# A change to a kernel

A Trainium2 kernel in Tile. Each change is traced through the code before it is run; then its result is given, and at the end why.

## The inputs

From the reference program:

~~~python
D_MODEL = 1024
BATCH = 1
SEQ = 512
DEPTH = 1
HEAD_DIM = 64
N_DIFF_HEADS = (D_MODEL // 2) // (2 * HEAD_DIM)
N_DIL_HEADS = (D_MODEL // 2) // HEAD_DIM
DIFF_WIDTH = N_DIFF_HEADS * 2 * HEAD_DIM
DIL_WIDTH = N_DIL_HEADS * HEAD_DIM
MIX_WIDTH = DIFF_WIDTH + DIL_WIDTH
D_FF = 256 * ((8 * D_MODEL // 3 + 255) // 256)
DILATED_CONFIGS = ((128, 1), (512, 4), (2048, 16))
NUM_BUCKETS = 32
MAX_DISTANCE = 2048
N_BIAS_COLS = 2 * N_DIFF_HEADS + N_DIL_HEADS
Q_BLOCK = 128
EPS = 1e-6
kernel_name = 'hybrid_diffattn_dilated_macaron'
_drawn_inputs = setup_inputs
def setup_inputs(seed: int = 0) -> dict:
    key = jax.random.key(seed)
    ks = jax.random.split(key, 20)
    f32 = jnp.float32
    nrm = lambda k, shape, scale: jax.random.normal(k, shape, f32) * scale
    gain = lambda k, shape: 1.0 + 0.05 * jax.random.normal(k, shape, f32)
    return {
        'x': jax.random.normal(ks[0], (BATCH, SEQ, D_MODEL), f32),
        'ffn1_norm': gain(ks[1], (DEPTH, D_MODEL)),
        'ffn1_w_gate': nrm(ks[2], (DEPTH, D_MODEL, D_FF), D_MODEL ** -0.5),
        'ffn1_w_up': nrm(ks[3], (DEPTH, D_MODEL, D_FF), D_MODEL ** -0.5),
        'ffn1_w_down': nrm(ks[4], (DEPTH, D_FF, D_MODEL), D_FF ** -0.5),
        'mix_norm': gain(ks[5], (DEPTH, D_MODEL)),
        'w_in': nrm(ks[6], (DEPTH, D_MODEL, 3 * MIX_WIDTH), D_MODEL ** -0.5),
        'lambda_q1': nrm(ks[7], (DEPTH, HEAD_DIM), 0.1),
        'lambda_k1': nrm(ks[8], (DEPTH, HEAD_DIM), 0.1),
        'lambda_q2': nrm(ks[9], (DEPTH, HEAD_DIM), 0.1),
        'lambda_k2': nrm(ks[10], (DEPTH, HEAD_DIM), 0.1),
        'subln_gain': gain(ks[11], (DEPTH, 2 * HEAD_DIM)),
        'w_out': nrm(ks[12], (DEPTH, MIX_WIDTH, D_MODEL), MIX_WIDTH ** -0.5),
        'ffn2_norm': gain(ks[13], (DEPTH, D_MODEL)),
        'ffn2_w_gate': nrm(ks[14], (DEPTH, D_MODEL, D_FF), D_MODEL ** -0.5),
        'ffn2_w_up': nrm(ks[15], (DEPTH, D_MODEL, D_FF), D_MODEL ** -0.5),
        'ffn2_w_down': nrm(ks[16], (DEPTH, D_FF, D_MODEL), D_FF ** -0.5),
        'rel_bias': nrm(ks[17], (NUM_BUCKETS, N_BIAS_COLS), 0.3),
        'final_norm': gain(ks[18], (D_MODEL,)),
    }
def setup_inputs(seed=0):
    import zlib
    import numpy as np
    out = dict(_drawn_inputs(seed))
    spreads = {}
    factors = {'lambda_k1': 25.056,
     'lambda_q2': 27.944,
     'lambda_k2': 42.028,
     'ffn2_norm': 3.125,
     'lambda_q1': 8.0,
     'mix_norm': 3.91}
    for name, (base, spread) in spreads.items():
        noise = np.random.default_rng([zlib.crc32(name.encode()), seed]).standard_normal(out[name].shape)
        drawn = base * np.exp(spread * noise) if base else spread * noise
        out[name] = __import__('jax').numpy.asarray(drawn.astype(out[name].dtype))
    for name, factor in factors.items():
        out[name] = (out[name] * factor).astype(out[name].dtype)
    return out
~~~

## The kernel

This version passes the check below. Parts that the changes do not touch are left out, as marked.

~~~python
import heapq
import math
from contextlib import ExitStack
import numpy as np
import concourse.bacc as _bacc
import concourse.bass as bass
import concourse.tile as _tile
from concourse import mybir
from concourse._compat import with_exitstack
from concourse.bass_utils import run_bass_kernel_spmd as _run
from concourse.masks import make_identity
F32 = mybir.dt.float32
# ... lines 13 to 17 left out
P = 128
S = 512
# ... lines 20 to 24 left out
NQ = S // P
# ... lines 26 to 45 left out
HS = S // 2
# ... lines 47 to 67 left out
def tile_macaron(ctx: ExitStack, tc, xs, xT, wf, wgu1, wst1, wd1, wdg1, wqk, wv, wo, wgu2, wst2, wd2,
                 wdg2, lams, relb, onehot, addc, out):
    nc = tc.nc
    V, A, G, T = nc.vector, nc.scalar, nc.gpsimd, nc.tensor
    ctx.enter_context(tc.manual_schedule(engines={mybir.EngineType.PE}))
    cp = ctx.enter_context(tc.tile_pool(name="cp", bufs=1))
    sl = ctx.enter_context(tc.tile_pool(name="sl", bufs=1))
    tp = ctx.enter_context(tc.tile_pool(name="tp", bufs=2))
    wp = ctx.enter_context(tc.tile_pool(name="wp", bufs=3))
    sp = ctx.enter_context(tc.tile_pool(name="sp", bufs=4))
    pp = ctx.enter_context(tc.tile_pool(name="pp", bufs=4, space=PSUM))
    dp = ctx.enter_context(tc.tile_pool(name="dp", bufs=1, space=DRAM))
    def slot(i, nm, dt=F32):
        return sl.tile([P, S], dt, tag=f"slot{i}", name=nm)
    def mm_bank(nm):
        return pp.tile([P, S], F32, tag="mm", name=nm, bufs=4)
    cp.tile([P, 96], F32, tag="pad", name="pad")
    xh = [cp.tile([P, S], F32R, tag=f"xh{k}", name=f"xh{k}") for k in range(KD)]
    xl = [cp.tile([P, S], F32R, tag=f"xl{k}", name=f"xl{k}") for k in range(KD)]
    sq = cp.tile([P, S], F32, tag="sq", name="sq")
    ones_m = cp.tile([P, P], F32, tag="ones", name="ones_m")
    ident = cp.tile([P, P], F32, tag="ident", name="ident")
    x = [None] + [cp.tile([P, S], F32, tag=f"x{k}", name=f"x{k}")[:] for k in range(1, KD)]
    x0 = sp.tile([P, S + 4 * KD + 1], F32, tag="x0", name="x0", bufs=1)
    sm = x0[:, S:]
    x[0] = x0[:, :S]
    w_all = wp.tile([P, 6 * PLACE], F32R, tag="w", name="w", bufs=1)
# ... lines 95 to 100 left out
        raw = wp.tile([P, 1024], F32, tag="raw", name=f"raw_{nm}")
# ... lines 102 to 107 left out
        raw, h, l = load_w(src, nm, n, shift)
        split_w(raw, h, l, 0, n)
        return h, l
    def mm3(po, wh, wl, mh, ml, first, last, on=False):
        T.matmul(po, wh, mh, start=first, stop=False, skip_group_check=on)
        T.matmul(po, wh, ml, start=False, stop=False, skip_group_check=on)
        T.matmul(po, wl, mh, start=False, stop=last, skip_group_check=on)
    def gain(norm, k):
        return sm[:, norm * KD + k:norm * KD + k + 1]
    def split_x(k, norm, h, l, both=False):
        g = gain(norm, k)
        if both:
            A.activation(h[:, :256], x[k][:, :256], AF.Copy, scale=g)
            V.tensor_scalar_mul(h[:, 256:], x[k][:, 256:], g)
        else:
            A.activation(h[:], x[k], AF.Copy, scale=g)
        V.scalar_tensor_tensor(l[:], x[k], g, h[:].bitcast(F32), op0=ALU.mult, op1=ALU.subtract)
    def early_x(nm):
        return ([slot(28 + k, f"eh{nm}{k}", F32R) for k in range(KD)],
                [slot(36 + k, f"el{nm}{k}", F32R) for k in range(KD)])
    def square_x(k):
        if k == 0:
            A.activation(sq[:], x[k], AF.Square)
        else:
            t = tp.tile([P, S], F32, tag="ob", name=f"sqt{k}")
            A.activation(t[:], x[k], AF.Square)
            G.tensor_tensor(sq[:], sq[:], t[:], op=ALU.add)
    def rsqrt_steps(v, n, nm):
        yi = sp.tile([P, n], I32, tag=f"yi{n}", name=f"yi_{nm}", bufs=2)
        t = sp.tile([P, n], F32, tag=f"yt{n}", name=f"yt_{nm}", bufs=2)
# ... lines 138 to 151 left out
    def rstd(nm, res):
        def means():
            ps = pp.tile([P, S], F32, tag="t" if nm == "n3" else "s", name=f"st_{nm}", bufs=2)
# ... lines 155 to 157 left out
            v = sp.tile([P, NQ], F32, tag="nv", name=f"nv_{nm}", bufs=1)
            V.tensor_scalar_add(v[:], ps[:, :NQ], EPS)
            y = rsqrt_small(v[:], NQ, nm)
            col = res["col"] = sp.tile([P, NQ], F32, tag="rcol", name=f"rcol_{nm}", bufs=1)
            V.tensor_copy(col[:], y)
            dg = res["dg"] = tp.tile([P, S], F32, tag="ptb", name=f"dg_{nm}")
            for i in range(NQ):
                V.tensor_scalar_mul(dg[:, i * P:(i + 1) * P], ident[:], col[:, i:i + 1])
        def spread():
            pb = pp.tile([P, S], F32, tag="s", name=f"bc_{nm}", bufs=2)
            T.matmul(pb[:], ones_m[:], res["dg"][:], start=True, stop=True)
            bc = res["bc"] = cp.tile([P, S], F32, tag="rbc", name=f"rbc_{nm}")
            V.tensor_copy(bc[:], pb[:])
        return means, spread
    def ffn(wgu, wst, wd, wdg, n0, n1, norm, early, res, nm, hooks, ended, first=None,
# ... lines 173 to 176 left out
        def activated(j, t):
            h = ah[j] = slot(j, f"ah{nm}{j}", F32R)
            l = al[j] = slot(JF + j, f"al{nm}{j}", F32R)
# ... lines 180 to 186 left out
        def gate(j, pg, pu):
            t1 = tp.tile([P, S], F32, tag="ptb", name=f"t1{nm}{j}")
            if j < n0:
# ... lines 190 to 192 left out
                t2 = tp.tile([P, S], F32, tag="ob", name=f"t2{nm}{j}")
# ... lines 194 to 199 left out
        def normed_x(p):
            for k in (2 * p, 2 * p + 1):
                n = slot(8 + k, f"nx{nm}{k}")
                nx.append(n)
# ... lines 204 to 207 left out
        def t_places():
            rows = [tp.tile([P, 5 * HS], F32R, tag=f"pr{p % 2}", name=f"tt{nm}{p}")
                    for p in range(4)]
            more = tp.tile([P, 12 * HS], F32R, tag="tx", name=f"tx{nm}", bufs=1)
            tl.extend(t[:, :4 * HS] for t in rows)
            th.extend(more[:, 4 * p * HS:4 * (p + 1) * HS] for p in range(3))
            th.append([t[:, 4 * HS:] for t in rows])
        def t_sums(p, i, q):
# ... lines 216 to 218 left out
            u0, u1 = slice(0, HS), slice(HS, S)
# ... lines 220 to 225 left out
        def t_casts(p, i):
            t = nx[2 * p + i]
            u0, u1 = slice(0, HS), slice(HS, S)
# ... lines 229 to 233 left out
        def t_rests(p, i):
# ... lines 235 to 238 left out
            else:
                for q in range(2):
                    V.tensor_tensor(tl[p][:, i * S + q * HS:i * S + (q + 1) * HS],
                                    t[:, q * HS:(q + 1) * HS],
                                    th[p][2 * i + q].bitcast(F32), op=ALU.subtract)
        left, right = slice(0, HS), slice(HS, S)
# ... lines 245 to 253 left out
        for o in (SEVEN[i] for i in (0, 3, 1, 2, 4, 5, 6)):
            for u in pair:
                begin.setdefault(u, len(ops))
                ops.append((u, o))
                starts.append(now)
                now += STEP
        for u in units[2:]:
            begin[u] = len(ops)
            seven = LAST_SEVEN if last is not None and u == units[-1] else SEVEN
            for o in (("p",),) if u[0] == "p" else seven:
                ops.append((u, o))
                starts.append(now)
                now += PLAIN_STEP if u[0] == "p" else STEP
        starts.append(now)
# ... lines 268 to 281 left out
        def weight_sums(u):
# ... lines 283 to 285 left out
            for i, (a, b) in enumerate(((a21, a22), (a11, a21))):
                t = slot(sum_slots(u)[i], f"s{2 * i + 1}{nm}{'_'.join(map(str, u))}")
                nc.sync.dma_start(t[:], a)
                nc.gpsimd.dma_start(t[:], b, accum_op=ALU.add)
                sums[u].append(t)
        def load_first():
            g[n1] = {r: slot(i, f"g{r}{nm}{n1}") for r, i in enumerate(FIRST_GATES)}
            for u in pair:
                raws[u] = [wp.tile([P, 1024], F32, tag="raw", name=f"raw0{nm}{u[0]}")]
                nc.sync.dma_start(raws[u][0][:], rows(u)[0])
        def load_ends():
            t = wp.tile([P, 1024], F32, tag="raw", name=f"raw1{nm}")
            for i, u in enumerate(pair):
                e = t[:, i * 512:(i + 1) * 512]
                nc.sync.dma_start(e, rows(u)[1][:, 512:])
                raws[u].append(e)
        def load(u):
            raws[u] = []
            whole = [wd[u[1]]] if u[0] == "p" else [rows(u)[0], rows(u)[1][:, 512:]]
            for a in whole:
                t = wp.tile([P, 1024], F32, tag="raw", name=f"raw{len(raws[u])}{nm}{u[0]}")
                nc.sync.dma_start(t[:, :a.shape[-1]], a)
                raws[u].append(t)
# ... lines 309 to 316 left out
        def total(t):
            u, o = ops[t]
            r0 = raws[u][0]
            if o[0] == "s2":
                s2 = second[u] = tp.tile([P, S], F32, tag="ob", name=f"s2{nm}{t}")[:]
# ... lines 322 to 324 left out
        def high(t):
# ... lines 326 to 330 left out
            else:
                if not half:
                    h, l = w_place(ODD)
                    half.extend([(h[:, :512], l[:, :512]), (h[:, 512:], l[:, 512:])])
# ... lines 335 to 341 left out
        def moving(u, block):
# ... lines 343 to 348 left out
            c = slice(i * HS, (i + 1) * HS)
# ... lines 350 to 354 left out
        def put(time, f, *a):
            at(time, 0, f, *a)
# ... lines 357 to 368 left out
        def product(t):
            u, o = ops[t]
            h, l = made.pop(t)
            if o[0] == "p":
                m = u[1]
                po = mm_bank(f"pd{nm}{m}")
                for k in range(PLAIN):
                    c = slice(k * P, (k + 1) * P)
                    mm3(po[:], h[:, c], l[:, c], ah[k][:], al[k][:], k == 0, k == PLAIN - 1)
                put(starts[t + 1], stt, x[m], po[:], 0.5, x[m], ALU.add)
                return
            if t == begin[u]:
                made[u] = {}
                for b, tag in zip("wxyz", bank_tags(u)):
                    made[u][b] = pp.tile([P, S], F32, tag=tag, name=f"p{b}{u[0]}{nm}{t}",
                                         bufs=4 if tag == "mm" else 2)[:, :HS]
# ... lines 385 to 394 left out
            elif o[0] == "s2":
                at(starts[t + 1], -1, A.copy, banks["y"], banks["x"])
            elif u[0] == "d":
# ... lines 398 to 406 left out
        def pair_step(t, u, o, banks):
# ... lines 408 to 410 left out
            def silu(r, c, p, scale=1.0):
                if r not in g.setdefault(j, {}):
                    g[j][r] = tp.tile([P, S], F32, tag="ptb", name=f"g{r}{nm}{j}")
                A.activation(g[j][r][:, c], p, AF.Silu, scale=scale)
            if o == "s3":
                put(t, A.copy, p7, pz)
            elif u[0] == "g":
# ... lines 418 to 422 left out
                elif o == "s1":
                    put(t, add, res["bc"][:, right], py, p7)
                elif o == "a22":
                    put(t, add, p7, px, p7)
                    put(t + 2 * STEP * (j > n1), silu, 1, slice(0, S), res["bc"][:], -1.0)
                elif o == "s4":
                    put(t, silu, 0, right, py)
            else:
# ... lines 431 to 433 left out
                elif o == "s1":
                    put(t, add, sq[:, right], py, p7)
                elif o == "a22":
                    put(t, add, sq[:, left], px, p7)
                    put(t, stt, g1[:], sq[:], -1.0, g1[:], ALU.mult)
                elif o == "s4":
                    put(t, mul, g0[:, right], py, g0[:, right])
                    kept(j, t - STEP, t - 3 * STEP, t)
        def kept(j, t1, t0, t2):
# ... lines 443 to 450 left out
            if j < PLAIN:
                for r, t in ((1, t1), (0, t2)):
                    h = ah[j + r] = slot(j + r, f"ah{nm}{j + r}", F32R)
                    l = al[j + r] = slot(JF + j + r, f"al{nm}{j + r}", F32R)
                    parts(t + STEP, h[:], l[:], g[j][r][:])
                return
            places = [lambda n=n, i=i: slot(i, f"h{n}{nm}{j}", F32R)
# ... lines 458 to 498 left out
        def down_step(t, u, o, banks):
# ... lines 500 to 507 left out
            elif o == "a12":
                put(t, stt, x0_[:, left], pw, 0.5, x0_[:, left], ALU.add)
            elif o == "s1":
                put(t, stt, x1_[:, right], py, -0.5, x1_[:, right], ALU.add)
            elif o == "a22":
# ... lines 513 to 517 left out
            elif group == 1 and o in ("a22", "s4"):
                ended(m + (o == "a22"), t, put)
        def schedule():
            seen = {}
            for t, (u, o) in enumerate(ops):
# ... lines 523 to 526 left out
                else:
# ... lines 528 to 540 left out
                    if o[0] in ("s2", "s4"):
                        if u == pair[1] and o[0] == "s2":
                            at(starts[t] - 5 * STEP, 2.9, total, t)
                        elif t == begin["u", n1 + 2] + 2:
# ... lines 545 to 575 left out
        for j in range(j0, n1):
# ... lines 577 to 583 left out
            if j == 2 and first is not None:
                pg, pu = [pp.tile([P, S], F32, tag="t", name=f"p{c}{nm}2", bufs=2) for c in "gu"]
# ... lines 586 to 606 left out
            due.append((j, pg, pu))
# ... lines 608 to 612 left out
    few = sp.tile([P, 10], F32, tag="few", name="few", bufs=1)
# ... lines 614 to 616 left out
    warm = pp.tile([P, S], F32, tag="s", name="warm", bufs=2)
# ... lines 618 to 624 left out
    with tc.manual_schedule(engines={mybir.EngineType.DVE, mybir.EngineType.Activation}):
        for t in range(4):
            raw = wp.tile([P, 1024], F32, tag="raw", name=f"raw_f{t}")
            h, l = w_place()
            for kk in range(2):
# ... lines 630 to 634 left out
                pieces = [(0, 256), (256, 512)] if k == 0 else [(kk * 512, kk * 512 + 512)]
                for c0, c1 in pieces:
                    nc.sync.dma_start(raw[:, c0:c1], wf[t, :, c0:c1])
                split_x(k, 0, early[0][k], early[1][k], k == 0)
                for c0, c1 in pieces:
# ... lines 640 to 642 left out
                else:
                    sqts[k] = slot(4 + k, f"sqt{k}")
# ... lines 645 to 657 left out
    def bias_load():
        oh = tp.tile([P, 1280], F32, tag="pr0", name="oh")
        ohr = tp.tile([P, 1280], F32R, tag="pr0", name="ohr")
        rb, rbr = oh[:, RL:RL + 32], ohr[:, RL:RL + 16]
        ac = tp.tile([P, 1280], F32, tag="pr1", name="ac")
# ... lines 663 to 667 left out
        bias_in.extend([oh, ohr, rb, rbr, ac])
# ... lines 669 to 678 left out
    def bias_rows():
        oh, ohr, rb, rbr, ac = bias_in
        bv = tp.tile([P, 1280], F32, tag="pr1", name="bv")[:16, :RL]
        for c0 in (0, 320):
            pb = pp.tile([P, S], F32, tag="s", name=f"pbias{c0}", bufs=2)
# ... lines 684 to 688 left out
    def lam_steps():
# ... lines 690 to 692 left out
        ls = sp.tile([P, 2], F32, tag="lme", name="ls", bufs=1)
# ... lines 694 to 707 left out
    def strip(h, i):
        b = slot(8 + i, f"strip{h}")
# ... lines 710 to 716 left out
    def squared(m, t, put, mixer=False):
# ... lines 718 to 720 left out
        sqt = {}
        def square():
            sqt[0] = tp.tile([P, S], F32, tag="ptb", name=f"sqd{m}")
            A.activation(sqt[0][:], x[m], AF.Square)
        put(t + STEP, square)
        late = 2 if not mixer or m > 5 or m == 0 else 2 if m < 4 else 2
        put(t + late * STEP, lambda: V.tensor_tensor(sq[:], sq[:], sqt[0][:], op=ALU.add))
    def to_mixer(m, t, put):
        g = gain(1, m)
        put(t + STEP, lambda: A.activation(xh[m][:], x[m], AF.Copy, scale=g))
        squared(m, t, put, True)
        late = 2 if m > 5 or m < 2 else 2 if m < 4 else 8
        put(t + late * STEP, lambda: V.scalar_tensor_tensor(xl[m][:], x[m], g, xh[m][:].bitcast(F32),
                                                  op0=ALU.mult, op1=ALU.subtract))
    ffn(wgu1, wst1, wd1, wdg1, EARLY[0], PAIRED[0], 0, early, n1, "a", {(2, 3): spread}, to_mixer,
        firsts, (bias_load, bias_parts, bias_rows, lam_steps))
    plan = ["v0", "q0", "q1", "v1", "q2", "q3", "q4", "v2", "q5", "q6", "v3", "q7"]
    v_end = [8 * plan.index(f"v{u // 2}") + 8 for u in range(8)]
    at = {}
    def put(t, rank, f, *a):
        at.setdefault(t, []).append((rank, f, a))
    units, chunks = [], []
    held = {}
    def unit(src, nm, shift=0):
        units.append((src, nm, 1024, shift))
        return len(units) - 1
    loaded, ready, later = {}, {}, []
    def load(n):
        if n < len(units) and n not in loaded:
            loaded[n] = load_w(*units[n])
            ready[n] = loaded[n][1:]
    def high(n, c):
        raw, h, l = loaded[n]
        A.copy(h[:, c:c + 512], raw[:, c:c + 512])
    def low(n, c):
        raw, h, l = loaded[n]
        V.tensor_tensor(l[:, c:c + 512], raw[:, c:c + 512], h[:, c:c + 512].bitcast(F32),
                        op=ALU.subtract)
    def prep(n, now=False):
        if n >= len(units):
            return
        load(n)
        for c in (0, 512):
            if now:
                split_w(*loaded[n], c, c + 512)
            else:
                later.append((lambda c=c: high(n, c), lambda c=c: low(n, c)))
    def ahead(n):
        prep(n + 2)
# ... lines 770 to 776 stand in the diff
    TURN_AT, VALUES_AT, NEXT = (5, 7, 8), (7, 10), 4
    BLOCKS = (((0, 0), (1, 0), (1, 1)), ((2, 0), (3, 0), (2, 1), (3, 1)), ((2, 2), (3, 2), (3, 3)))
    TO = (0, 384, 896)
    def split_v(u, i, po, col, part):
# ... lines 781 to 793 stand in the diff
            A.activation(t[:, :, :HD], a, AF.Copy, scale=col)
        else:
            V.scalar_tensor_tensor(t[:, :, HD:], a, col, t[:, :, :HD].bitcast(F32),
                                   op0=ALU.mult, op1=ALU.subtract)
    def v_chunks(qr):
        vi, hf = qr // 2, qr % 2
        us = [unit(wv[qr, c], f"v{qr}{c}", WIDE) for c in range(2)]
        st = {}
        def chunk(c):
            i, kh = (c % 4, c // 4) if qr == 0 else (c // 2, c % 2)
            if c == 0:
                ahead(us[0])
            if kh == 0:
                st[i] = mm_bank(f"pv{qr}{i}")
            po = st[i][:, :256]
            wh, wl = ready[us[kh]]
            xs = slice(i * P, (i + 1) * P)
            if c == 0:
                T.matmul(po[:, :P], xh[0][:, xs], wh[:, :P], start=True, stop=True)
            for k in range(4 * kh, 4 * kh + 4):
                o = (k % 4) * 256
                T.matmul(po, xh[k][:, xs], wh[:, o:o + 256], start=k == 0, stop=False)
                T.matmul(po, xl[k][:, xs], wh[:, o:o + 256], start=False, stop=False)
                T.matmul(po, xh[k][:, xs], wl[:, o:o + 256], start=False, stop=k == KD - 1)
            if kh == 1:
                col = held["col"][:, i:i + 1]
                if vi == 1:
                    for j in range(2):
                        part = 2 * qr + j, i, po[:, j * P:(j + 1) * P], col
                        split_v(*part, 0)
                        put(8 * plan.index(f"v{qr}") + c + 1, 5.2, split_v, *part, 1)
                else:
                    if hf == 0:
                        vt[vi, i] = slot(vi * 4 + i, f"v{vi}{i}")
                    A.activation(vt[vi, i][:, hf * 256:hf * 256 + 256], po, AF.Copy, scale=col)
            if c == (3 if qr == 0 else 7):
                ahead(us[1])
        return [lambda c=c: chunk(c) for c in range(2 * NQ)]
    qk = {}
    lo, hi = slice(0, 64), slice(64, 128)
    def qk_chunks(u):
        us = [unit(wqk[u, hf], f"qk{u}{hf}") for hf in range(2)]
        st = {}
        def chunk(k):
            if k == 0:
                st["pq"] = mm_bank(f"pq{u}")
                st["pk"] = mm_bank(f"pk{u}")
            wh, wl = ahead(us[k // 4]) if k % 4 == 0 else ready[us[k // 4]]
            for c, pt in ((0, st["pq"]), (1, st["pk"])):
                o = (k % 4) * 256 + c * P
                mm3(pt[:], wh[:, o:o + P], wl[:, o:o + P], xh[k][:], xl[k][:],
                    k == 0, k == KD - 1)
        def tiles():
            b0 = 31 + (u % 2) * 6
            qk[u] = [slot(b0 + i, f"{n}{u}", F32R)
                     for i, n in enumerate(("q0", "q1", "k0", "k1", "l0", "l1"))]
            return qk[u]
        def scaled():
            tq = st["tq"] = slot(28, f"tq{u}")
            tk = st["tk"] = slot(30, f"tk{u}")
            V.scalar_tensor_tensor(tq[:], st["pq"][:], -(HD ** -0.5), held["bc"][:],
                                   op0=ALU.mult, op1=ALU.mult)
            V.tensor_tensor(tk[:], st["pk"][:], held["bc"][:], op=ALU.mult)
            return tq, tk
        def evac_q():
            q0, q1, k0, k1, l0, l1 = tiles()
            tq, tk = scaled()
            A.copy(k0[lo, :], tk[lo, :])
            A.copy(k1[hi, :], tk[hi, :])
            A.copy(q0[lo, :], tq[lo, :])
            A.copy(q1[hi, :], tq[hi, :])
        def evac_k():
            q0, q1, k0, k1, l0, l1 = qk[u]
            tq, tk = st["tq"], st["tk"]
            def other_half(t, a, b):
                nc.sync.dma_start(t[b, :].bitcast(F32), t[a, :].bitcast(F32))
            other_half(k0, lo, hi)
            other_half(k1, hi, lo)
            for a, b, kx, lx in ((lo, hi, k0, l0), (hi, lo, k1, l1)):
                V.tensor_tensor(lx[a, :], tk[a, :], kx[a, :].bitcast(F32), op=ALU.subtract)
                other_half(lx, a, b)
            for a, b, qx in ((lo, hi, q0), (hi, lo, q1)):
                V.tensor_tensor(qx[b, :], tq[a, :], qx[a, :].bitcast(F32), op=ALU.subtract)
        def evac_now():
            q0, q1, k0, k1, l0, l1 = tiles()
            tq, tk = scaled() if u != 7 else (st["tq"], st["tk"])
            for a, b, qx, kx, lx in ((lo, hi, q0, k0, l0), (hi, lo, q1, k1, l1)):
                A.copy(qx[a, :], tq[a, :])
                V.tensor_tensor(qx[b, :], tq[a, :], qx[a, :].bitcast(F32), op=ALU.subtract)
                A.copy(kx[a, :], tk[a, :])
                A.copy(kx[b, :], tk[a, :])
                V.tensor_tensor(lx[a, :], tk[a, :], kx[a, :].bitcast(F32), op=ALU.subtract)
            for a, b, lx in ((lo, hi, l0), (hi, lo, l1)):
# ... lines 887 to 893 stand in the diff
        elif u in SPREAD:
            def send(t, *places):
                for o, a in zip(places, (lo, hi)):
                    for b in (lo, hi):
                        nc.sync.dma_start(o[b, :].bitcast(F32), t[a, :].bitcast(F32))
            def cast_k():
                q0, q1, k0, k1, l0, l1 = tiles()
                t = st["kh"] = slot(0, f"kh{u}", F32R)
                A.copy(t[:], st["tk"][:])
                send(t, k0, k1)
            def low_k():
                q0, q1, k0, k1, l0, l1 = qk[u]
                t = slot(1, f"kl{u}", F32R)
                V.tensor_tensor(t[:], st["tk"][:], st["kh"][:].bitcast(F32), op=ALU.subtract)
                send(t, l0, l1)
            def cast_q(n):
                a = (lo, hi)[n]
                A.copy(qk[u][n][a, :], st["tq"][a, :])
            def low_q(n):
# ... lines 913 to 919 stand in the diff
                put(e + 2 + n, 6.7, cast_q, n)
                put(e + 4 + n, 11, low_q, n)
        else:
            put(e, 11, evac_q)
            put(e + 1, 11, evac_k)
# ... lines 925 to 932 stand in the diff
        n1 = whole["ps"] if p == 3 else t1
        u0, u1 = slice(0, HS), slice(HS, S)
        def less(a, b, c):
            V.tensor_tensor(a, b, c, op=ALU.subtract)
        def negative(a, b, c):
            V.scalar_tensor_tensor(a, b, -1.0, c, op0=ALU.mult, op1=ALU.subtract)
        steps = [lambda: less(t0[:, u0], t0[:, u0], t0[:, u1]),
                 lambda: less(t0[:, u1], n1[:, u1], t0[:, u1]),
                 lambda: negative(t1[:, u1], n1[:, u1], t0[:, u0]),
                 lambda: negative(t1[:, u0], t1[:, u1], n1[:, u0])]
# ... lines 943 to 953 stand in the diff
                b[n] = mh[2 * p + 1][:, u], ml[2 * p + 1][:, u]
            for n, i, u in (("t1", 0, u0), ("t3", 0, u1), ("t4", 1, u0), ("t2", 1, u1)):
                b[n] = o[i][:, u], o[2 + i][:, u]
        def high(i):
            A.copy(o[i], (t0, t1)[i][:])
        def rest(i):
            V.tensor_tensor(o[2 + i], (t0, t1)[i][:], o[i].bitcast(F32), op=ALU.subtract)
        if p == 3:
            place()
            for f in steps:
                f()
            return high, rest
        return steps + [place] + [lambda i=i, f=f: f(i) for f in (high, rest) for i in range(2)]
    def turned(u):
        if u % 2:
            p, steps = u // 2, []
            if p < 3:
                put(TURN[p][0], 12.5, lambda: steps.extend(mixed_t(p)))
                for i, t in enumerate(TURN[p]):
                    put(t, 12.6, lambda i=i: steps[i]())
    def attention(u, s):
        diff = u < 4
        st = {}
        def begin():
            st["b"] = [strip(2 * u + m, (u % 2) * 2 + m) for m in range(2)]
            st["pr"] = [tp.tile([P, 1280], F32, tag=f"pr{m}", name=f"pr{u}{m}") for m in range(2)]
            t = sp.tile([P, 9, NQ], F32, tag="mx", name=f"small{u}", bufs=3)
            for i, n in enumerate(("mx", "ls", "rl")):
                st[n] = t[:, 2 * i:2 * i + 2, :]
            for i, n in enumerate(("cc", "cs", "ss")):
                st[n] = t[:, 6 + i, :]
        def score(m, i):
            q0, q1, k0, k1, l0, l1 = qk[u]
            qs, ks, ls = ((q0, k0, l0), (q1, k1, l1))[m]
            w = (i + 1) * P
            n = max(w, 256)
            ps = pp.tile([P, S], F32, tag="s", name=f"sc{u}{m}{i}", bufs=2)
            qi = slice(i * P, (i + 1) * P)
            T.matmul(ps[:, :n], qs[:, qi], ks[:, :n], start=True, stop=False)
            T.matmul(ps[:, :n], qs[:, qi], ls[:, :n], start=False, stop=True)
            pi = st["pr"][m][:, OFF[i]:OFF[i] + w]
            V.tensor_tensor_reduce(out=pi, in0=ps[:, :w], in1=st["b"][m][:, w - 1::-1],
                                   op0=ALU.add, op1=ALU.min, scale=1.0, scalar=3.0e38,
                                   accum_out=st["mx"][:, m, i:i + 1])
            A.activation(pi, pi, AF.Exp, scale=-1.0, bias=st["mx"][:, m, i:i + 1],
                         accum_out=st["ls"][:, m, i:i + 1])
        def combine(i):
            V.reciprocal(st["rl"][:, :, i:i + 1], st["ls"][:, :, i:i + 1])
            if diff:
                c = st["cc"][:, i:i + 1]
                V.scalar_tensor_tensor(c, st["ls"][:, 0, i:i + 1], nlam[:],
                                       st["rl"][:, 1, i:i + 1], op0=ALU.mult, op1=ALU.mult)
                ri = slice(OFF[i], OFF[i] + (i + 1) * P)
                p0, p1 = st["pr"]
                V.scalar_tensor_tensor(p0[:, ri], p1[:, ri], c, p0[:, ri],
                                       op0=ALU.mult, op1=ALU.add)
        def turn(m, i):
            w = (i + 1) * P
            pt = pp.tile([P, S], F32, tag="t", name=f"pt{u}{m}{i}", bufs=2)
            for k in range(i + 1):
                T.transpose(pt[:, k * P:(k + 1) * P],
                            st["pr"][m][:, OFF[i] + k * P:OFF[i] + (k + 1) * P], ident[:])
            ptb = tp.tile([P, S], F32, tag="ptb", name=f"ptb{u}{m}{i}", bufs=2)
            if (u, m, i) == (6, 1, NQ - 1):
                V.tensor_copy(ptb[:, :w], pt[:, :w])
            else:
                A.copy(ptb[:, :w], pt[:, :w])
            st["ptb", m, i] = ptb
        def values(m, i):
            if "po" not in st:
                st["po"] = mm_bank(f"po{u}")
                st["po3"] = st["po"][:].rearrange("p (i d) -> p i d", i=NQ)
# ... lines 1026 to 1032 stand in the diff
            ob_ = tp.tile([P, S], F32, tag="ob", name=f"ob{u}")
            ob = st["ob"] = ob_[:].rearrange("p (i d) -> p i d", i=NQ)
            if diff:
                V.tensor_scalar_mul(st["cs"][:], st["rl"][:, 0, :], kap[:])
                for i in range(NQ):
                    A.activation(ob[:, i, :], st["po3"][:, i, :], AF.Square,
                                 scale=st["cs"][:, i:i + 1], accum_out=st["ss"][:, i:i + 1])
        def mean():
            f = st["f"] = sp.tile([P, NQ, 1], F32, tag="f", name=f"f{u}", bufs=2)
            f2 = st["f2"] = f[:].rearrange("p i o -> p (i o)")
            ss = st["ss"]
            V.scalar_tensor_tensor(f2, ss[:], kap_top[:], st["cs"][:], op0=ALU.is_le, op1=ALU.mult)
            V.tensor_scalar(ss[:], ss[:], 1.0 / P, kap_eps[:], op0=ALU.mult, op1=ALU.add)
            st["y"], st["rs"] = rsqrt_steps(ss[:], NQ, f"a{u}")
        def scale(a=0, b=NQ):
            po3, ob = st["po3"][:, a:b], st["ob"][:, a:b]
            if diff:
                V.tensor_tensor(st["f2"], st["f2"], st["y"], op=ALU.mult)
                V.tensor_tensor(ob, po3, st["f"][:, a:b].to_broadcast([P, b - a, P]), op=ALU.mult)
            else:
                for m in range(2):
                    r = st["rl"][:, m, a:b].rearrange("p (i o) -> p i o", o=1)
                    V.tensor_tensor(ob[:, :, m * HD:(m + 1) * HD],
                                    po3[:, :, m * HD:(m + 1) * HD],
                                    r.to_broadcast([P, b - a, HD]), op=ALU.mult)
        def finish():
            ot = pp.tile([P, S], F32, tag="t", name=f"ot{u}", bufs=2)
            for i in range(NQ):
                T.transpose(ot[:, i * P:(i + 1) * P], st["ob"][:, i, :], ident[:])
            h = mh[u] = slot(12 + 2 * u, f"mh{u}", F32R)
            l = ml[u] = slot(13 + 2 * u, f"ml{u}", F32R)
            if diff:
                A.activation(h[:], ot[:], AF.Copy, scale=sub8[:])
            else:
                A.copy(h[:], ot[:])
            st["ot"] = ot
        def finish_whole():
            w = whole[u] = slot(WHOLE[u], f"mx{u}")
            if u == 7:
                whole["ps"] = st["ot"]
                return
            if u == 5:
                A.copy(w[:], st["ot"][:])
                return
            nc.gpsimd.dma_start(w[:], mh[u][:].bitcast(F32))
            nc.gpsimd.dma_start(w[:], ml[u][:].bitcast(F32), accum_op=ALU.add)
        def finish_low():
            h, l, ot = mh[u], ml[u], st["ot"]
            if diff:
# ... lines 1082 to 1085 left out
        def divide(m, i):
# ... lines 1087 to 1091 left out
            else:
                A.activation(pi, pi, AF.Copy, scale=r)
        def turn_parts(m, n):
            if "tx" not in st:
                st["tx"] = tp.tile([P, 12 * HS], F32R, tag="tx", name=f"tx{u}", bufs=1)
            pt = pp.tile([P, S], F32, tag="t", name=f"pt{u}{m}{n}", bufs=2)
# ... lines 1098 to 1102 left out
            h, l = [st["tx"][:, a + TO[n]:a + TO[n] + w] for a in (0, 1280)]
# ... lines 1104 to 1108 left out
        def values_parts(m, hh):
            if hh == 0:
                st["po", m] = mm_bank(f"po{u}{m}")
            last = 2 * hh + 1
            for k in range(last + 1):
                c = P if k == last else 0
                w = vt[u, k // 2][:, k % 2 * 256 + m * P:k % 2 * 256 + m * P + P]
                for q in range(2):
                    o = q * 1280 + TO[hh] + k * 256
                    T.matmul(st["po", m][:, hh * 256 + c:hh * 256 + 256], w,
                             st["tx"][:, o:o + 256 - c],
                             start=k == q == 0, stop=k == last and q == 1, skip_group_check=True)
        def join(m):
            if m == 0:
                whole[u] = slot(WHOLE[u], f"mx{u}")
            t = tp.tile([P, S], F32, tag="ob", name=f"lo{u}{m}")
            po = st["po", m]
            A.copy(t[lo, :], po[hi, :])
            V.tensor_tensor(whole[u][(lo, hi)[m], :], po[lo, :], t[lo, :], op=ALU.add)
        def joined_high():
            h = mh[u] = slot(12 + 2 * u, f"mh{u}", F32R)
            A.copy(h[:], whole[u][:])
        def joined_low():
            l = ml[u] = slot(13 + 2 * u, f"ml{u}", F32R)
# ... lines 1133 to 1135 left out
        if u in STACKED:
# ... lines 1137 to 1152 left out
        tv = max(s + (2 if quick else 5 if diff else 4), v_end[u])
        for i in range(NQ):
# ... lines 1155 to 1157 left out
            if diff:
# ... lines 1159 to 1166 left out
        if diff:
# ... lines 1168 to 1171 left out
        if quick:
            put(e - 1, 13, scale, 0, NQ - 1)
            put(e, 9, scale, NQ - 1, NQ)
        else:
            put(e, 7, scale)
# ... lines 1177 to 1187 left out
    WO = 3
# ... lines 1189 to 1213 left out
    with tc.manual_schedule(engines={mybir.EngineType.PE, mybir.EngineType.DVE,
                                     mybir.EngineType.Activation}):
        lows = []
        for t in range(max(len(chunks), max(at) + 1)):
# ... lines 1218 to 1228 left out
            if later:
                hi_, lo_ = later.pop(0)
                hi_()
                lows.append(lo_)
# ... lines 1233 to 1236 left out
    for i, m in enumerate((WO + 1, WO + 3)):
        a11, a12, a21, a22 = [wo[m + j // 2][:, j % 2 * 512:j % 2 * 512 + 512] for j in range(4)]
        for j, n, parts in ((0, "s3", (a11, a21)), (1, "s2", (a21, a22, a11)),
                            (2, "s1", (a21, a22)), (3, "s4", (a21, a22, a11, a12))):
            t = sums[m, n] = slot((32, 8)[i] + j, f"{n}wo{m}")
# ... lines 1242 to 1247 left out
    def put(t, f, *a):
        count[0] += 1
        evs.append((t, count[0], f, a))
    def load_pair(m):
        raws[m] = []
        for a in (wo[m], wo[m + 1][:, 512:]):
            t = wp.tile([P, 1024], F32, tag="raw", name=f"raw_wo{m}_{len(raws[m])}")
            nc.sync.dma_start(t[:, :a.shape[-1]], a)
            raws[m].append(t)
# ... lines 1257 to 1261 left out
    def piece_high(t):
        if not half:
            h, l = w_place(ODD)
            half.extend([(h[:, :512], l[:, :512]), (h[:, 512:], l[:, 512:])])
# ... lines 1266 to 1270 left out
    def product(t):
        m, (o, bank, block) = seq[t]
        h, l = made.pop(t)
        if o == "a11":
            tags = ("t", "s", "s", "t") if m == WO + 1 else ("mm",) * 4
            banks[m] = {n: pp.tile([P, S], F32, tag=g, name=f"pv{n}wo{m}",
                                   bufs=4 if g == "mm" else 2)[:, :HS]
                        for n, g in zip("wxyz", tags)}
        if t == 0:
            T.matmul(banks[m]["w"][:, :P], h[:, :P], mixed[0]["b11"][0][:, :P],
                     start=True, stop=False, skip_group_check=True)
        seeded = o not in ("a11", "s3")
        for p in range(4):
            c = slice(p * P, (p + 1) * P)
            mm3(banks[m][bank], h[:, c], l[:, c], *mixed[p][block], not seeded and p == 0, p == 3,
                seeded)
    def settle(t):
        m, (o, bank, _) = seq[t]
        ps = banks[m][bank]
        left, right = slice(0, HS), slice(HS, S)
        p7 = held["bc"][:, left]
        def add(k, c, f, a):
            V.scalar_tensor_tensor(x[k][:, c], a, f, x[k][:, c], op0=ALU.mult, op1=ALU.add)
        if o == "a11":
            A.copy(banks[m]["x"], ps)
        elif o == "s3":
            A.copy(p7, ps)
            add(m + 1, left, -1.0, p7)
            add(m + 1, right, -1.0, p7)
        elif o == "s2":
            A.copy(banks[m]["y"], ps)
        elif o == "a12":
            add(m, left, 1.0, ps)
        elif o == "s1":
            add(m + 1, right, -1.0, ps)
        elif o == "a22":
            add(m + 1, left, -1.0, ps)
        else:
            add(m, right, 1.0, ps)
    def early_high(k):
        A.activation(early[0][k][:], x[k], AF.Copy, scale=gain(2, k))
    def early_low(k):
        V.scalar_tensor_tensor(early[1][k][:], x[k], gain(2, k), early[0][k][:].bitcast(F32),
                               op0=ALU.mult, op1=ALU.subtract)
    def add_mixed(m):
        V.tensor_tensor(x[m], wo_ps[m][:], x[m], op=ALU.add)
    def third():
        wo_ps[WO] = mm_bank(f"pwo{WO}")
        wo_mm(WO, range(KD))
    def square(k):
        if k == 0:
            A.activation(sq[:], x[k], AF.Square)
        else:
            sqt[k] = (slot(3 + k, f"sqt{k}") if k < 5 else
                      tp.tile([P, S], F32, tag="ptb" if k == 7 else "ob", name=f"sqt{k}"))
            A.activation(sqt[k][:], x[k], AF.Square)
    def add_square(k):
        V.tensor_tensor(sq[:], sq[:], sqt[k][:], op=ALU.add)
    wo3, last_t, sqt = wo_units[WO], [], {}
    load(wo3)
    load_pair(WO + 1)
    for m in range(WO):
        wo_mm(m, [KD - 1])
    put(-1.3, high, wo3, 0)
    put(-1.2, low, wo3, 0)
    put(-1.1, lambda: last_t.extend(mixed_t(3)))
    put(-0.65, piece_high, 0)
    put(-0.1, high, wo3, 512)
    put(-0.05, low, wo3, 512)
    put(0, piece_high, 1)
    put(0, third)
    put(0.1, piece_low, 0)
    put(0.5, piece_high, 2)
    put(0.6, piece_low, 1)
    put(1.0, piece_high, 3)
    put(1.1, lambda: last_t[0](0))
    put(1.2, lambda: last_t[0](1))
    put(1.3, piece_low, 2)
    put(1.4, lambda: last_t[1](0))
    put(1.5, lambda: last_t[1](1))
    put(2.1, piece_low, 3)
    for k, t, h, r, e, q in ((0, 3.5, 4.1, 4.7, 6.0, 0), (1, 4.2, 5.1, 7.2, 6.2, 9.3),
                             (2, 4.6, 6.6, 8.6, 16.5, 10.0), (3, 7.0, 9.7, 10.3, 16.6, 16.7)):
        put(t, add_mixed, k)
        put(h, early_high, k)
        put(r, square, k)
        put(e, early_low, k)
        if k:
            put(q, add_square, k)
    def early_raw(hf):
        raw = early_w[0, hf] = wp.tile([P, 1024], F32, tag="raw", name=f"raw_gub0_{hf}")
        nc.sync.dma_start(raw[:], wgu2[0, hf])
    def early_weights(hf, t):
        w = early_w[0, hf] = (early_w[0, hf], *w_place())
        for c in (0, 512):
            put(t + c / 900, A.copy, w[1][:, c:c + 512], w[0][:, c:c + 512])
            put(t + 2 + c / 900, V.tensor_tensor, w[2][:, c:c + 512], w[0][:, c:c + 512],
                w[1][:, c:c + 512].bitcast(F32), ALU.subtract)
    put(8.0, load_pair, WO + 3)
    for hf, t, u in ((0, 14.0, 19.2), (1, 17.0, 22.5)):
        put(t, early_raw, hf)
        put(u, early_weights, hf, u)
    start = [5.19 + 1.31 * i for i in range(len(seq) + 1)]
    for i, (m, (o, _, _)) in enumerate(seq):
        if i > 3:
            t = max(start[i // 2 * 2 - 4] if i > 5 else 5.2, start[i] - 4.1)
            put(t + 0.5 * (i % 2), piece_high, i)
            put(t + 0.7 + 0.5 * (i % 2), piece_low, i)
        put(start[i], product, i)
        put(start[i + 1] - 0.02, settle, i)
        if o in ("a22", "s4"):
            k, t = m + (o == "a22"), start[i + 1]
            put(t + 1.6, early_high, k)
            put(t + 2.2, square, k)
            put({5: 21.7, 4: 22.3, 7: 25.2, 6: 26}[k], early_low, k)
            put({5: 22.9, 4: 23.6, 7: 26.1, 6: 26.5}[k], add_square, k)
    with tc.manual_schedule(engines={mybir.EngineType.DVE, mybir.EngineType.Activation}):
        while evs:
# ... lines 1389 to 1395 stand in the diff
    def last(t, o, put):
        left, right = slice(0, HS), slice(HS, S)
        if o == "s3":
            fin["sq"] = [slot(4 + i, f"sql{i}") for i in range(2)]
        q6, q7 = fin["sq"]
        for name, n, q, c in (("a12", KD - 2, q6, left), ("a22", KD - 1, q7, left),
                              ("s1", KD - 1, q7, right), ("s4", KD - 2, q6, right)):
            if o == name:
                put(t, A.activation, q[:, c], x[n][:, c], AF.Square)
        if o == "s3":
            put(t, A.activation, root[:], eps[:], AF.Sqrt)
        elif o == "s1":
            put(t, final_means, 0)
        elif o == "s4":
            put(t, final_end)
    def final_means(hh):
        ps = pp.tile([P, S], F32, tag="mm", name=f"st_n4{hh}", bufs=4)
        n = NQ // 2
        for i in range(n):
            c = slice((hh * n + i) * P, (hh * n + i + 1) * P)
            for q, src in enumerate((sq, *fin["sq"])):
                T.matmul(ps[:, i:i + 1], src[:, c], ones_d[:, 0:1], start=q == 0, stop=q == 2)
        y = sp.tile([P, n], F32, tag="yt4", name=f"ly{hh}", bufs=2)
        t = sp.tile([P, n], F32, tag="mx", name=f"lt{hh}", bufs=3)
        A.activation(y[:], ps[:, :n], AF.Sqrt, bias=eps[:])
        V.reciprocal(y[:], y[:])
        V.scalar_tensor_tensor(t[:], y[:], -0.5, y[:], op0=ALU.mult, op1=ALU.mult)
        V.scalar_tensor_tensor(t[:], ps[:, :n], EPS, t[:], op0=ALU.add, op1=ALU.mult)
        V.scalar_tensor_tensor(y[:], t[:], 1.5, y[:], op0=ALU.add, op1=ALU.mult)
        dg = fin["dg", hh] = tp.tile([P, S], F32, tag="ptb", name=f"dgl{hh}")
        for i in range(n):
            V.tensor_scalar_mul(dg[:, i * P:(i + 1) * P], ident[:], y[:, i:i + 1])
    def final_spread(hh):
        pb = fin["pb", hh] = pp.tile([P, S], F32, tag="mm", name=f"bcl{hh}", bufs=4)
        T.matmul(pb[:, :HS], ones_m[:], fin["dg", hh][:, :HS], start=True, stop=True)
    def final_out(hh, pairs):
        c = slice(hh * HS, (hh + 1) * HS)
        pb = fin["pb", hh]
        for g2 in pairs:
            y = cp.tile([P, S], F32, tag=f"xh{hh * 4 + g2}", name=f"y{hh}{g2}")
            y2 = y[:].rearrange("p (m q) -> p m q", m=2)
            for j in range(2):
                m = 2 * g2 + j
                V.scalar_tensor_tensor(y2[:, j, :], x[m][:, c], sm[:, 3 * KD + m:3 * KD + m + 1],
                                       pb[:, :HS], op0=ALU.mult, op1=ALU.mult)
# ... lines 1441 to 1458 left out
_OUT_SHAPE = [D, S]
# ... lines 1460 to 1477 left out
def kernel(x, ffn1_norm, ffn1_w_gate, ffn1_w_up, ffn1_w_down, mix_norm, w_in,
# ... lines 1479 to 1537 left out
    args = [nc.dram_tensor(n + "_dram", arrays[n].shape, mybir.dt.from_np(arrays[n].dtype),
                           kind="ExternalInput").ap() for n in _INS]
    args.append(nc.dram_tensor("out_0_dram", _OUT_SHAPE, F32, kind="ExternalOutput").ap())
# ... lines 1541 to 1544 left out
~~~

## The check

Each version is built for the chip and then run in the instruction-level simulator with its race detector on. The run must end, and the outputs must be finite and agree with the reference within bounds. A version can fail by a data race, a semaphore race, a deadlock, NaN or inf, wrong values, a read of memory that it has not written, or a refusal by the build. The simulator fills memory that was never written with NaN and refuses most reads of bytes that still belong to an earlier tile. Tile gives a tile its slot at its first write; tiles of one tag take their slots in the order in which the code first writes them, while other ready work may be reordered; a deadlock over slots is found when the kernel is built.

## Change 1, to the kernel above

~~~diff
--- before.py
+++ after.py
@@ -770,7 +770,7 @@
         load(n + 3)
         return ready[n]
     vt = {}
-    STACKED = (4, 5)
+    STACKED = (4, 5, 6)
     SPREAD = (5, 6)
     SOONER = (2, 3)
     DIVS = ((1, 1, 1, 1), (1, 1, 1, 1))
@@ -781,13 +781,12 @@
         if u not in STACKED:
             if part:
                 return
-            if (u, i // 2) not in vt:
-                vt[6, i // 2] = vt[7, i // 2] = slot(4 + i // 2, f"v3{i}")
-            o = i % 2 * 256 + (u - 6) * P
-            A.activation(vt[u, i // 2][:, o:o + P], po, AF.Copy, scale=col)
+            if i == 0:
+                vt[u] = slot(WHOLE[u], f"v{u}")
+            A.activation(vt[u][:, i * P:(i + 1) * P], po, AF.Copy, scale=col)
             return
         if i % 2 == part == 0:
-            vt[u, i // 2] = slot(2 * u - 4 + i // 2, f"v{u}{i}", F32R)
+            vt[u, i // 2] = slot((4, 6, 4)[u - 4] + i // 2, f"v{u}{i}", F32R)
         t = vt[u, i // 2][:, i % 2 * 256:i % 2 * 256 + 256].rearrange("p (m c) -> p m c", m=2)
         a = po.rearrange("p (m c) -> p m c", m=2)
         if part == 0:
@@ -887,7 +886,7 @@
                 A.copy(lx[b, :], lx[a, :].bitcast(F32))
         e = 8 * plan.index(f"q{u}") + 7
         if u == 7:
-            put(e, 11, scaled)
+            put(e, 10.1 if u == 7 else 11, scaled)
             put(e + 1, 2.5, evac_now)
         elif u in DIRECT:
             put(e, 11, evac_now)
@@ -913,7 +912,7 @@
                 a, b = ((lo, hi), (hi, lo))[n]
                 V.tensor_tensor(qk[u][n][b, :], st["tq"][a, :], qk[u][n][a, :].bitcast(F32),
                                 op=ALU.subtract)
-            put(e, 11, scaled)
+            put(e, 10.1 if u == 7 else 11, scaled)
             put(e + 1, 6.7, cast_k)
             put(e + 2, 7, low_k)
             for n in range(2):
@@ -925,8 +924,8 @@
         return [lambda k=k: chunk(k) for k in range(KD)]
     mh, ml, whole, mixed = [None] * KD, [None] * KD, {}, [None] * 4
     WHOLE = (29, 43, 24, 25, 26, 27, 29, 43)
-    TURN = ((83, 84, 85, 86, 87, 87, 88, 88, 89), (88, 89, 90, 91, 92, 92, 93, 93, 94),
-            (93, 93, 94, 94, 95, 95, 95, 102, 102))
+    TURN = ((74, 75, 75, 76, 76, 77, 77, 78, 78), (88, 89, 90, 91, 96, 96, 97, 97, 98),
+            (96, 96, 97, 97, 98, 99, 100, 102, 103))
     def mixed_t(p):
         o = []
         t0, t1 = whole[2 * p], whole[2 * p + 1]
@@ -943,11 +942,8 @@
         def place():
             if p == 0:
                 o.extend(slot(i, f"tm{i}", F32R)[:] for i in range(4))
-            elif p == 1:
-                t = tp.tile([P, 12 * HS], F32R, tag="tx", name="txm", bufs=1)
-                o.extend(t[:, i * S:(i + 1) * S] for i in range(4))
-            else:
-                o.extend(cp.tile([P, S], F32R, tag=f"{n}{2 * p - 4 + i}", name=f"tm{n}{p}{i}")[:]
+            else:
+                o.extend(cp.tile([P, S], F32R, tag=f"{n}{(4, 0, 2)[p - 1] + i}", name=f"tm{n}{p}{i}")[:]
                          for n in ("xh", "xl") for i in range(2))
             b = mixed[p] = {"b11": (mh[2 * p][:, u0], ml[2 * p][:, u0])}
             for n, u in (("b21", u0), ("b22", u1)):
@@ -1026,7 +1022,7 @@
             d0, dn = (0, P) if diff else (m * HD, HD)
             fo = (u % 4) * P
             for k in range(i + 1):
-                vk = vt[0, k][:, fo + d0:fo + d0 + dn] if diff else vt[u, k // 2][:, k % 2 * 256 + (u - 6) * P + d0:k % 2 * 256 + (u - 6) * P + d0 + dn]
+                vk = vt[0, k][:, fo + d0:fo + d0 + dn] if diff else vt[u][:, k * P + d0:k * P + d0 + dn]
                 T.matmul(st["po3"][:, i, d0:d0 + dn], st["ptb", m, i][:, k * P:(k + 1) * P], vk,
                          start=k == 0, stop=k == i)
         def squares():
@@ -1389,7 +1385,7 @@
             e = min(evs, key=lambda e: e[:2])
             evs.remove(e)
             e[2](*e[3])
-    for i in range(4):
+    for i in range(6):
         xh[i], xl[i] = [cp.tile([P, S], F32R, tag=f"{n}{i}", name=f"{n}b{i}") for n in ("xh", "xl")]
     G.memset(eps[:], EPS)
     fin = {}
~~~

### Trace

1. Hunks in order.
 - STACKED gains unit 6, so unit 6 takes the `divide`/`turn_parts`/`values_parts`/`join` path and tag "tx".
 - `split_v`: unit 7 alone gets `vt[7]` in `slot(WHOLE[7])`, which is slot 43. Stacked values go to slots 4,5 (u=4), 6,7 (u=5) and 4,5 (u=6).
 - The `scaled` rank becomes 10.1 for u=7. The same text appears in the SPREAD branch.
 - TURN: pair 0 moves from 83..89 to 74..78; pairs 1 and 2 also move.
 - `place` for p=1 leaves "tx" for xh4, xh5, xl4, xl5; p=2 and p=3 keep xh0.. and xh2...
 - `values` reads `vt[u][:, k * P + d0:...]`.
 - After the projection, six xh/xl pairs are reopened instead of four.

2. Plan times. Entry n of `plan` runs chunks 8n to 8n+7. v2 is entry 7 (56..63), q5 is 8 (64..71), q6 is 9 (72..79), v3 is 10 (80..87) and q7 is 11 (88..95).

3. Unit 7's value shape. The writer is `A.activation(vt[u][:, i * P:(i + 1) * P], po, ...)` for i = 0..3, which fills columns 0..511. The reader takes `k * P + d0` with dn = 64, k up to 3 and m up to 1, so its slice ends at 384+64+64 = 512, and its last column is 511. Every read column is written. Part 1 returns early, and i=0 comes first under that name. The f32 dtype agrees with the f32 `ptb`. This is consistent.

4. Unit 6's value shape. `values_parts` reads `vt[u, k // 2]`, and `split_v` writes those keys for u=6 because `part = 2 * qr + j` gives 6 at qr=3, j=0. The list `(4, 6, 4)[u - 4]` has an index 2. Both halves are written: part 0 fills `[:, :, :HD]` on ACT, and part 1 fills `[:, :, HD:]` at rank 5.2 one step later. The keys match.

5. Does slot 4 for v6 collide with v4? v6's first write is at chunk 81 (i=0, kh=1 is c=1). Unit 4's `values_parts` must be traced before that. The attention start times are in left-out lines, so this remains open.

6. Does slot 43 for v7 collide? It held `mx1`, which is read by `mixed_t(0)` as t1. Formerly pair 0 turned at 83..89, after the v7 write near 81. With TURN[0] = 74..78 the last read is `rest(1)` at 78, so `mx1` can be released in time. The earlier turn therefore serves v7. Later, `mx7` takes slot 43 after v7's last value reads, in `finish_whole` for u=7, and finishing needs those values. That closes.

7. What else does the earlier turn of pair 0 move? `turned` issues nine steps: the four subtractions at 74, 75, 75, 76, `place` at 76, then `high(0)` 77, `high(1)` 77, `rest(0)` 78, `rest(1)` 78. `place` for p=0 is `slot(i, f"tm{i}", F32R)` for i = 0..3. So tm0 is first written into slot 0 at 77 by `A.copy(o[i], ...)`, and tm1 into slot 1 at 77.

8. Who else uses slots 0 and 1? `cast_k` has `st["kh"] = slot(0, f"kh{u}", F32R)` and `low_k` has `slot(1, f"kl{u}", F32R)`, with SPREAD = (5, 6).
 - For u=5, e = 71: kh5 is written at 72 and kl5 at 73. Both precede 77, and their readers (`send` and `low_k`) wait on nothing of tm0. That order is harmless.
 - For u=6, e = 79: kh6 is written at 80 and kl6 at 81. These now come after tm0 and tm1 at 77.

9. Before the change, pair 0's `high` ran at 87 and 88, so the order in slot 0 was kh5, kh6, tm0. Now it is kh5, tm0, kh6. Pool `sl` has bufs=1, so kh6 gets slot 0 only when every accessor of tm0 is done.

10. When is tm0 last read? `b[n] = o[i][:, u], o[2 + i][:, u]` puts tm0 into `mixed[0]` under "t1" and "t3", and tm1 under "t4" and "t2". The printed reader of these is the projection's `mm3(banks[m][bank], h[:, c], l[:, c], *mixed[p][block], ...)`, traced after the attention loop, from time 5.19 of the later schedule. Reads go by block name from `seq`, which is left out; the seven-product scheme with pieces a11..s4 uses such blocks. So tm0 and tm1 stay live until then.

11. Can PE reach that product without kh6? `cast_k` ends in `send(t, k0, k1)`, DMAs that fill unit 6's k0 and k1. `score` for u=6 multiplies `qs[:, qi], ks[:, :n]` from `qk[6]`. PE is under `manual_schedule` for the whole kernel, so those scores are ahead of the projection's products on the PE queue, and the scheduler may not move a product in front of them.

12. The cycle: `A.copy(t[:], st["tk"][:])` into kh6 waits for slot 0; slot 0 waits for the products' reads of tm0; the products follow unit 6's scores in PE order; the scores wait for k0/k1, which come from kh6. ACT is also under manual order in this loop, so ACT stops at `cast_k`, including every later softmax `Exp`. Nothing in it depends on timing.

13. Could u=6 avoid the SPREAD branch? The chain is `if u == 7`, `elif u in DIRECT`, `elif u in SPREAD`. DIRECT's definition is not printed. Listing 6 in SPREAD would be pointless if DIRECT held it, so the branch is taken to run for u=6. This is an unseen condition.

14. Remaining places. For p=1, xh4, xh5, xl4 and xl5 were last read by q7's chunks, ending at 95. `place` is at TURN[1][4] = 96 and the casts are at 96..97, so that order works. "tx" is freed for unit 6 because txm no longer holds it. Pair 2's casts start at TURN[2][5] = 99, into xh0, xh1, xl0 and xl1, also after q7. Reopening `range(6)` after the product loop covers the four new tags and adds no bytes. The rank 10.1 text in the SPREAD branch is inert, as u=7 never arrives there.

15. Weighing. The slot order tm0 (77) before kh6 (80) is fixed by the code and closes a cycle through PE order. The possible clash of v6 with v4 is of the same class and unproven. Data widths and names agree. The forecast is a slot deadlock found at build, with residual doubt over DIRECT.

Verdict before the run: it deadlocks (chance of passing: 10 in 100).

### Result

The version deadlocked.

~~~text
DeadlockException: Deadlock detected!
Tile strip15_6236 (needed by I-6237, InstDMACopy from kernel.py::711) is waiting for a slot of tag 'slot11' of pool 'sl' (bufs=1); all of that tag's slots are held by strip11_5698.
Tile s3wo6_6526 (needed by I-6527, InstDMACopy from kernel.py::1238) is waiting for a slot of tag 'slot8' of pool 'sl' (bufs=1); all of that tag's slots are held by strip12_5865.
Tile s2wo6_6529 (needed by I-6530, InstDMACopy from kernel.py::1238) is waiting for a slot of tag 'slot9' of pool 'sl' (bufs=1); all of that tag's slots are held by strip13_5867.
Tile raw_wo1_6071 (needed by I-6072, InstDMACopy from kernel.py::102) is waiting for a slot of tag 'raw' of pool 'wp' (bufs=3); all of that tag's slots are held by raw_qk70_5732, raw_qk71_5816, raw_wo0_6042.
Tile kh6_5810 (needed by I-5811, InstTensorCopy from kernel.py::901) is waiting for a slot of tag 'slot0' of pool 'sl' (bufs=1); all of that tag's slots are held by tm0_5742.
Tile s1wo6_6533 (needed by I-6534, InstDMACopy from kernel.py::1238) is waiting for a slot of tag 'slot10' of pool 'sl' (bufs=1); all of that tag's slots are held by strip14_6234.
If the tiles on a line above must be live at the same time, raise bufs= for their tag or give some of them another tag.
  line 1537, in kernel: with _tile.TileContext(nc) as tc:
~~~

## Trying a fix

Steps 8 to 12 found it: `kh6_5810` waits for `slot0`, held by `tm0_5742`; `kl6` would meet tm1 likewise. Both need places free by 80 and 81: slot 29 after mx0's reads at 78, slot 5 between v4 and v6's second tile. Moving TURN back would block v7.

~~~diff
--- before.py
+++ after.py
@@ -898,10 +898,10 @@
             def cast_k():
                 q0, q1, k0, k1, l0, l1 = tiles()
-                t = st["kh"] = slot(0, f"kh{u}", F32R)
+                t = st["kh"] = slot((0, 29)[u - 5], f"kh{u}", F32R)
                 A.copy(t[:], st["tk"][:])
                 send(t, k0, k1)
             def low_k():
                 q0, q1, k0, k1, l0, l1 = qk[u]
-                t = slot(1, f"kl{u}", F32R)
+                t = slot((1, 5)[u - 5], f"kl{u}", F32R)
                 V.tensor_tensor(t[:], st["tk"][:], st["kh"][:].bitcast(F32), op=ALU.subtract)
                 send(t, l0, l1)
~~~

Slot 29 then runs mx0, kh6, mx6, and slot 5 runs v4's second tile, kl6 at 81, v6's second tile at chunk 85. Each successor waits only for short DMAs. No bytes are added. Slot 5 assumes that unit 4's value reads are done by 81, as v6's own write to slot 4 also needs. A second slot clash in unit 6's left-out stacked schedule, over "tx" or mh6, remains the main risk. Chance of passing: 68 in 100.

The patched version passed the check.

The run confirms the cure in the simulator, not on a chip; neither line was tested alone. Nothing of the change is given up; mx6 and v6's second tile now follow kh6's and kl6's transfers. The forecast's "Each successor waits only for short DMAs" is false: kh6 also waits for `rest(0)`, kl6 for v4's reads, whose times are left out, and mx6 also for `low_k`'s read of kh6.

## Why change 1 failed

The deciding rule is that a slot of a single-buffer tag is held until its tile's last access, and that a deadlock follows where a fixed engine order puts that access after work which itself waits, directly or through other tiles, for the slot. The rule comes from the code and the message. Before the change, the late turn of pair 0 protected these lines: the short-lived tiles had come and gone before the long-lived ones were written.

On a chip. The build stops while the instructions are being ordered, so no program exists and nothing reaches a chip.

The trace in hindsight. The forecast was right, by the real cause. Steps 7 to 12 decided it, and the recounted times agree.

Step 6 has one false claim: "`mx7` takes slot 43 after v7's last value reads, in `finish_whole` for u=7". That branch returns without a write; mx7 is first written by the `negative` steps of `mixed_t(3)`, which still come after v7's value reads.

Step 13 guessed at DIRECT, which is left out; the message's kh6 settles it. Step 10 leaned on the unseen `seq`, and the held tm0 supports it. Step 5's doubt about v6 against v4 in slot 4 is settled by the patched version, which keeps those slots and passes; the message cannot settle it, because ACT stops at kh6 (80) before v6's first write (81). Step 8's list leaves out v00 and v01, which `vt[vi, i] = slot(vi * 4 + i, ...)` puts in slots 0 and 1 before kh5; the change does not move them, so its conclusion stands.

To carry over. When the first write of a long-lived tile is moved earlier, list the tiles of its tag in the order of their first writes. Check that no tile that must wait for the long-lived tile's slot feeds work which, by data or by a fixed engine order, must precede the long-lived tile's last access.
